# A change to a kernel

A Trainium2 kernel in raw Bass. Each change is traced through the code before it is run; then its result is given, and at the end why.

## The inputs

From the reference program:

~~~python
D_MODEL = 2048
BATCH = 1
SEQ = 256
DEPTH = 1
DEC_BATCH = 1
DEC_SEQ = 32
PAST_LEN = 128
CHUNK = 64
D_CONV = 1024
CONV_WIDTH = 31
N_HEADS = 16
N_KV_HEADS = 4
HEAD_DIM = 64
GROUP = N_HEADS // N_KV_HEADS
D_ATTN = N_HEADS * HEAD_DIM
KV_DIM = N_KV_HEADS * HEAD_DIM
D_MIX = D_CONV + D_ATTN
IN_COLS = 2 * D_CONV + D_ATTN + 2 * KV_DIM
ROT_DIM = HEAD_DIM // 4
ROPE_THETA = 500000.0
WINDOW = 128
WINDOW_CHUNKS = WINDOW // CHUNK
N_MEM = 256
MEM_HEADS = 4
MEM_HEAD_DIM = 128
D_MEM = MEM_HEADS * MEM_HEAD_DIM
PEER_HEADS = 8
N_KEYS = 128
N_EXPERTS = N_KEYS * N_KEYS
PEER_DK = 256
PEER_TOPK = 16
PEER_BLOCK = 256
EPS = 1e-6
NEG = -1e30
kernel_name = "hymba_conformer_swa_peer_stream_step"
~~~

The reference program's inputs, by name, type and shape:

~~~text
x_prompt: float32 [1, 256, 2048]
x_sample: float32 [1, 32, 2048]
mem_prompt: float32 [1, 256, 2048]
cache_conv: float32 [1, 1, 30, 1024]
cache_swa_k: float32 [1, 1, 128, 4, 64]
cache_swa_v: float32 [1, 1, 128, 4, 64]
cache_mem_k: float32 [1, 1, 256, 4, 128]
cache_mem_v: float32 [1, 1, 256, 4, 128]
norm_mix_g: float32 [1, 2048]
w_in: float32 [1, 2048, 3584]
conv_dw_w: float32 [1, 31, 1024]
conv_dw_b: float32 [1, 1024]
conv_ln_g: float32 [1, 1024]
conv_ln_b: float32 [1, 1024]
swa_sinks: float32 [1, 16]
w_out: float32 [1, 2048, 2048]
norm_cross_g: float32 [1, 2048]
norm_mem_g: float32 [1, 2048]
w_cq: float32 [1, 2048, 512]
w_ck: float32 [1, 2048, 512]
w_cv: float32 [1, 2048, 512]
w_co: float32 [1, 512, 2048]
norm_ffn_g: float32 [1, 2048]
peer_wq: float32 [1, 2048, 2048]
peer_subkeys: float32 [1, 8, 2, 128, 128]
peer_u: float32 [1, 16384, 2048]
peer_v: float32 [1, 16384, 2048]
norm_final_g: float32 [2048]
~~~

## The kernel

This version passes the check below. Parts that the changes do not touch are left out, as marked.

~~~python
from contextlib import ExitStack, contextmanager
import concourse.bass as bass
import numpy as np
from concourse import mybir
F32 = mybir.dt.float32
F32R = mybir.dt.float32r
U32 = mybir.dt.uint32
ALU = mybir.AluOpType
ACT = mybir.ActivationFunctionType
AX = mybir.AxisListType
ds = bass.ds
P = 128
D = 2048
DT = D // P
NP_, NS = 256, 32
N = NP_ + NS
MEM = 256
CONV = 1024
CT = CONV // P
TAPS = 31
HIST = TAPS - 1
XW = HIST + NP_ + HIST + NS
YW = XW - HIST
S0 = HIST + NP_
HD = 64
CHUNK = 64
# ... lines 27 to 35 left out
GLU0, VKQ0, MEM0, OUT0, CQ0, CO0, PQ0, U0, V0 = 0, 16, 28, 36, 52, 56, 60, 76, 204
SLOTS = V0 + 128
RAW = 4
AHEAD = 2
MEM_K0, MEM_STEP = 0, 4
MEM_PARTS = 8 * DT // MEM_STEP
MEM_TWICE = 12
CONV_VKQ = 3
LN_K0 = 6
SILU_K = {13: (0, 4), 15: (4, 8)}
# ... lines 46 to 51 stand in the diff
CO_NEXT = {8: 2, 11: 3}
NA = 32
NU = NP_ - NA
UNITS, HEADS = 18, 8
GROUP = P // NA
GROUPS = HEADS // GROUP
# ... lines 58 to 70 left out
EXP = {n + 1: p for n, p in TOP.items()}
GATES = {n + 2: p for n, p in TOP.items()}
# ... lines 73 to 80 left out
A_CHUNK = 4
# ... lines 82 to 92 left out
C_ID, C_ONE, C_IOTA, C_ROT, C_COS, C_SIN, C_TOK = 0, 128, 256, 384, 512, 800, 1088
# ... lines 94 to 102 left out
        self.eng, self.sem, self.n, self.it = eng, sem, 0, 0
    def done(self, ins, by=1):
        ins.then_inc(self.sem, by)
        self.n += by
    def wait(self, back=0):
        self.eng.wait_ge(self.sem, self.it + self.n - back)
# ... lines 109 to 115 left out
def swa_units():
    units = []
    for g in range(4):
        lo, t0 = HD * (g % 2), 4 * (g // 2)
        for c in range(4):
            k0, k1 = max(0, c - 2) * CHUNK, (c + 1) * CHUNK
# ... lines 122 to 127 left out
        units.append(dict(kind="sample", g=g, lo=lo, t0=t0, q0=NP_, nq=NS, subs=1, rows=P, nk=WINDOW + NS,
                          pieces=[(0, P, 5), (P, NS, 4)], sink=8 + g))
    return units
def build(nc, dr):
    swa = swa_units()
    ctx = ExitStack()
    with ctx:
        def sb(where, name, shape, dt=F32):
            return where.enter_context(nc.sbuf_tensor(name, shape, dt))
        def sem(name):
            return ctx.enter_context(nc.semaphore(name))
# ... lines 139 to 151 left out
        with ExitStack() as o:
            raw = sb(o, "raw", [P, RAW, DT, P])
        wl = sb(ctx, "wl", [P, RAW, DT, P], F32R)
        with ExitStack() as o:
            memsq, memT = sb(o, "memsq", [P, DT, MEM]), sb(o, "memT", [P, DT, MEM])
# ... lines 157 to 168 left out
        with e:
# ... lines 170 to 181 left out
            with ExitStack() as o:
                kvT = sb(o, "kvT", [P, 4, N])
# ... lines 184 to 188 left out
            with ExitStack() as o:
                sb(o, "over_B", [P, 2 * DT * N])
                with ExitStack() as o1:
                    xg = sb(o1, "xg", [P, DT, N])
# ... lines 193 to 254 left out
        with v:
            sb(v, "over_ring", [P, 3 * D])
            hin, hin_a = sb(v, "hin", [P, BLK, NU]), sb(v, "hin_a", [P, BLK, NA])
            gin = sb(v, "gin", [P, BLK, NP_])
            ah = sb(v, "ah", [P, 2, BLK, NP_], F32R)
            sb(v, "over_hbg", [P, 64])
            al = sb(v, "al", [P, 2, BLK, NP_], F32R)
        acc = ctx.enter_context(nc.psum_tensor("acc", [P, 4, 512], F32))
        mis = ctx.enter_context(nc.psum_tensor("mis", [P, 4, 512], F32))
        ident, ones, iota = cst[:, C_ID:C_ID + P], cst[:, C_ONE:C_ONE + P], cst[:, C_IOTA:C_IOTA + P]
# ... lines 265 to 267 left out
        banks = [[tile[:, c, :] for c in range(DC)] for tile in (acc, mis)]
        spare = hT[:].rearrange("p a n -> p (a n)")
        part3, sres = spare[0:NS, 0:D], spare[0:NS, D:2 * D]
        ssq, sroot, srstd, stmp = sqt[:, 0:16], sqt[:, 16:20], sqt[:, 20:24], sqt[:, 24:28]
        def bcast(ap, n, axis):
            return ap.unsqueeze(axis).broadcast_to(list(ap.shape[:axis]) + [n] + list(ap.shape[axis:]))
        const_in, par_in = sem("const_in"), sem("par_in")
# ... lines 275 to 281 stand in the diff
        split_hi, split_lo = sem("split_hi"), sem("split_lo")
        sq_done, sq_used = sem("sq_done"), sem("sq_used")
        stat_done, root_done, rstd_done = sem("stat_done"), sem("root_done"), sem("rstd_done")
        pool_own, dve_own = sem("pool_own"), sem("dve_own")
        gate_done, sig_done, sgr_done = sem("gate_done"), sem("sig_done"), sem("sgr_done")
        hist_in, cache_in, conv_dve = sem("hist_in"), sem("cache_in"), sem("conv_dve")
        hist_zero, eps_ready, early_out, top_ready = sem("hist_zero"), sem("eps_ready"), sem("early_out"), sem("top_ready")
        vt_done, vt_out = sem("vt_done"), sem("vt_out")
        rot_done, rope_done = sem("rot_done"), sem("rope_done")
# ... lines 291 to 323 left out
        def swa_scores(k, un):
            lo, t0, g = un["lo"], un["t0"], un["g"]
            rows = slice(lo, lo + HD)
            if un["kind"] == "prompt":
                k0, nk = un["keys"]
# ... lines 329 to 334 left out
        def swa_value(un, j, n):
            a, ln, tile = un["pieces"][n]
            return (mis[un["lo"]:un["lo"] + HD, 3, P * j:P * j + P], vtok[0:ln, tile, HD * un["g"]:HD * un["g"] + HD],
                    probT[0:ln, 2 * n + j, :])
        def swa_result(un):
            rows, t = slice(un["lo"], un["lo"] + HD), 8 + un["t0"]
            src = mis[rows, 3, 0:4 * un["nq"]].rearrange("p (t q) -> p t q", t=4)
            at = (rows, slice(t, t + 4), slice(un["q0"], un["q0"] + un["nq"]))
# ... lines 343 to 347 left out
        SWA = dict(units=swa, sems=sw, scores=swa_scores, value=swa_value, result=swa_result, scale=HD ** -0.5)
        block = ctx.enter_context(nc.Block())
        @block.sync
        def _(sp):
            sp.dma_start(par[:], dr["par"]).then_inc(par_in, 16)
            for n in range(4):
                sp.dma_start(hT[:, 4 * n:4 * n + 4, :], dr["xT"][:, 4 * n:4 * n + 4, :]).then_inc(x_in[n], 16)
                if n == 0:
                    sp.dma_start(raw[:, 0], dr["w_mix"][0]).then_inc(raw_in[0], 16)
            sp.dma_start(raw[:, 1], dr["w_mix"][1]).then_inc(raw_in[1], 16)
            sp.dma_start(cst[:], dr["cst"]).then_inc(const_in, 16)
            for s in range(2, RAW):
                sp.dma_start(raw[:, s], dr["w_mix"][s]).then_inc(raw_in[s], 16)
            def stream(name, base, start, n_iters):
                with sp.Fori(start, n_iters) as i:
                    for s in range(4):
                        sp.wait_ge(slot_used, slot_no(base, i, s) - RAW + 1)
                        sp.dma_start(raw[:, s], dr[name][4 * i + s]).then_inc(raw_in[s], 16)
            stream("w_mix", GLU0, 1, 5)
            sp.wait_ge(slot_used, VKQ0)
# ... lines 368 to 372 left out
            for b in range(NBLK):
                if b % 4 == 0:
                    sp.wait_ge(slot_used, MEM0 + b // 4 + 1)
                    s = b // 4
                    sp.dma_start(raw[:, s], dr["w_mem"][4 + s]).then_inc(raw_in[s], 16)
# ... lines 378 to 391 left out
            for n in range(120, 128):
                sp.wait_ge(slot_used, U0 + n - RAW + 1)
                sp.dma_start(raw[:, n % 4], dr["u"][n]).then_inc(raw_in[n % 4], 16)
# ... lines 395 to 408 left out
            def v_iteration(i, last):
                for s in range(16):
                    b = 2 * i + s // 8
                    sp.wait_ge(slot_used, slot_no(V0, i, s, 16) - RAW + 1)
                    sp.dma_start(raw[:, s % 4], dr["v"][16 * i + s]).then_inc(raw_in[s % 4], 16)
# ... lines 414 to 429 left out
            sp.wait_ge(slot_used, V0)
# ... lines 431 to 440 left out
        def _(act):
            def hi_next(base, i, s, stride=4):
                n = s + AHEAD
                act.wait_ge(raw_in[n % 4], 16 * (base // 4 + (stride // 4) * i + n // 4 + 1))
                act.activation(wh[:, n % 4], raw[:, n % 4], ACT.Copy).then_inc(hi_done, 1)
            def split(dst, src, gain):
                act.activation(dst, src, ACT.Copy, scale=gain).then_inc(split_hi, 1)
            def one(ap):
                return ap.rearrange("p a n -> p (a n)")
            def norm_root(n, src, which, count, cols=N):
                act.wait_ge(which, count)
                if n:
                    act.wait_ge(rstd_done, n)
                act.activation(root[:, 0:cols], src[:, 0:cols], ACT.Sqrt, bias=eps[:, 0:1], scale=1.0 / D).then_inc(root_done, 1)
            act.wait_ge(par_in, 16)
            for t in range(DT):
                if t % 4 == 0:
                    act.wait_ge(x_in[t // 4], 16)
                if t == 4:
                    act.wait_ge(raw_in[0], 16)
                    act.activation(wh[:, 0], raw[:, 0], ACT.Copy).then_inc(hi_done, 1)
                split(xh[:, t, :], hT[:, t, :], par[:, Q_GMIX + t:Q_GMIX + t + 1])
            act.wait_ge(raw_in[1], 16)
            act.activation(wh[:, 1], raw[:, 1], ACT.Copy).then_inc(hi_done, 1)
            def glu_iteration(i, first=False, last=False):
                for s in range(4):
                    if not (last and s >= 4 - AHEAD):
                        hi_next(GLU0, i, s)
                    if last:
                        for t in range(4 * s, 4 * s + 4):
                            act.activation(xg[:, t, :], hT[:, t, :], ACT.Copy, scale=par[:, Q_GMIX + t:Q_GMIX + t + 1]).then_inc(xg_ready, 1)
                    if first and s == 0:
                        act.wait_ge(eps_ready, 1)
                        norm_root(0, mis[:, 2], sq_used, 8)
# ... lines 475 to 481 left out
            act.wait_ge(lo_done, VKQ0)
            act.sem_inc(hi_done, OUT0 - VKQ0)
            for n in range(4):
                at = slice(4 * n, 4 * n + 4)
                act.wait_ge(mem_in[n], 16)
                act.activation(memsq[:, at, :], memT[:, at, :], ACT.Square).then_inc(mem_sq, 1)
                act.wait_ge(mem_sq, n + 1)
# ... lines 489 to 499 stand in the diff
                    if k in hooks:
                        hooks[k]()
                    if 0 <= k - 3 < n:
                        un = units[k - 3]
                        act.wait_ge(S["turned"], k - 2)
                        if k >= 4:
                            act.wait_ge(S["value"], k - 3)
                        R = un["rows"]
                        for m, (a, ln, _) in enumerate(un["pieces"]):
                            last = act.activation(probT[0:ln, 2 * m:2 * m + un["subs"], 0:R],
                                                  mis[0:ln, 2, 256 * m:256 * m + P * un["subs"]].rearrange("p (j r) -> p j r", r=P)[:, :, 0:R], ACT.Copy)
                        last.then_inc(S["turnout"], 1)
                    if 0 <= k - 4 < n:
                        act.wait_ge(S["value"], k - 3)
                        dh, _, src = A["result"](units[k - 4])
                        act.activation(dh, src, ACT.Copy).then_inc(S["valhi"], 1)
                    if k < n:
                        un, r = units[k], k % 2
                        R = un["rows"]
                        act.wait_ge(S["negmax"], k + 1)
                        if k >= 3:
                            act.wait_ge(S["turned"], k - 2)
                        for j in range(un["subs"]):
                            last = act.activation(prob[0:R, k % 3, 256 * j:256 * j + un["nk"]], mis[0:R, r, 256 * j:256 * j + un["nk"]], ACT.Exp,
                                                  bias=small[0:R, r, 2 + j:3 + j], scale=A["scale"], accum_out=small[0:R, r, 6 + j:7 + j])
                        if A is SWA:
                            last = act.activation(small[:, r, 8:8 + un["subs"]], small[:, r, 4:4 + un["subs"]], ACT.Exp)
                        last.then_inc(S["prob"], 1)
            def ln_squares():
# ... lines 529 to 533 left out
            def ln_rootf():
                act.wait_ge(ln_var, 1)
                act.activation(root[:], acc[:, 1, 0:N], ACT.Sqrt, bias=eps[:, 0:1], scale=1.0 / CONV).then_inc(ln_root, 1)
            def conv_silu(t0, t1):
                act.wait_ge(ln_scaled, 1)
                for t in range(t0, t1):
                    act.activation(y[:, t, :], y[:, t, :], ACT.Silu, bias=par[:, Q_LB + t:Q_LB + t + 1],
                                   scale=par[:, Q_LG + t:Q_LG + t + 1]).then_inc(silu_done, 1)
            def conv_hi(t0, t1):
# ... lines 543 to 553 stand in the diff
                act.activation(mvtok[:, :, 2 * P * h:2 * P * h + 2 * P], mis[:, h, :].rearrange("p (m c) -> p m c", m=2),
                               ACT.Copy).then_inc(vt_out, 1)
            act.wait_ge(split_lo, DT + CT)
            act.wait_ge(slot_used, OUT0)
            act.wait_ge(early_out, 16 * 7)
            with act.Fori(0, 4) as i:
                for s in range(4):
                    hi_next(OUT0, i, s)
                    act.wait_ge(acc_free, slot_no(OUT0, i, s) + 5)
                    split(one(bh[:, ds(4 * i + s, 1), :]), one(hT[:, ds(4 * i + s, 1), :]), par[:, ds(Q_GCROSS + 4 * i + s, 1)])
            def cross_exp(h):
# ... lines 565 to 568 left out
                for t, (rows, src) in enumerate(((P, mis[:, 0, 0:MEM]), (P, mis[:, 0, MEM:2 * MEM]), (NS, sample_bank(h)[0:NS, 0:MEM]))):
                    last = act.activation(cprob[0:rows, r, MEM * t:MEM * t + MEM], src, ACT.Exp, bias=small[0:rows, r, 3 + t:4 + t],
                                          scale=P ** -0.5, accum_out=small[0:rows, r, 6 + t:7 + t])
                last.then_inc(cr["prob"], 1)
            def cross_turnout(h):
# ... lines 574 to 576 left out
                act.activation(probT[:].rearrange("p a b -> p (a b)"), mis[:, 2, :], ACT.Copy)
                act.activation(probS[:].rearrange("p a b -> p (a b)"), sample_bank(h)[:, MEM:MEM + 2 * NS], ACT.Copy).then_inc(cr["turnout"], 1)
            def cross_hi(h):
                act.wait_ge(cr["value"], h + 1)
                act.activation(ch[:, h, :], mis[:, 3, 0:N], ACT.Copy).then_inc(cr["valhi"], 1)
# ... lines 582 to 626 left out
            def normal_hi():
                for j in range(DT):
                    if j % 4 == 0:
# ... lines 630 to 632 left out
                        else:
                            act.wait_ge(slot_used, U0)
                    split(xuh[:, j, :], xn[:, j, 0:NU], par[:, Q_GFFN + j:Q_GFFN + j + 1])
            def pq_scores(i, s):
# ... lines 637 to 640 left out
                act.activation(stok[rows, SAMPLE_UNIT + h // 4, s % 2, :], mis[rows, s % 2, 2 * P:3 * P], ACT.Copy).then_inc(pq_out, 1)
# ... lines 642 to 651 left out
            def gelu_of(it_before):
                act.wait_ge(acc_free, slot_no(U0, it_before, 3) + 5)
# ... lines 654 to 667 left out
            def half_evac(q):
                act.wait_ge(slot_used, U0 + 2 * q + 2)
                if q >= 2:
                    act.wait_ge(acc_free, U0 + 2 * q + 2)
                c = 2 * (q % 2)
                act.activation(hsum[:, q % 2], acc[:, c:c + 2, NU:2 * NU], ACT.Copy).then_inc(half_out, 1)
            act.sem_inc(gelu_done, 1)
            def row_evac(to, c, count):
                if c == 0:
                    act.wait_ge(xrow_turned, count)
                act.activation(to[:, 512 * c:512 * c + 512], mis[:, c, :], ACT.Copy).then_inc(xrow_out, 1)
            def hst_evac(s):
                if s == 0:
                    act.wait_ge(hst_turned, 1)
                act.activation(hst[0:NS, 512 * s:512 * s + 512], mis[0:NS, s, :], ACT.Copy).then_inc(hst_copied, 1)
            def four_times(count):
                act.wait_ge(xs_ready, count)
                act.activation(xs4[:], bcast(xs[:], P // NS, 2), ACT.Copy).then_inc(xs4_ready, 1)
            def gelu_a(c):
                at = slice(A_CHUNK * c, A_CHUNK * c + A_CHUNK)
                act.wait_ge(dot_a_done, A_CHUNK * c + A_CHUNK)
                act.activation(hs_a[:, 1, at], hs_a[:, 0, at], ACT.Gelu).then_inc(gelu_a_done, 1)
# ... lines 690 to 715 left out
            def act_hi(b, r):
                act.wait_ge(prod_done, b + 1)
                act.activation(ah[:, r], gin[:], ACT.Copy).then_inc(ah_done, 1)
# ... lines 719 to 746 left out
            act.wait_ge(slot_used, V0)
# ... lines 748 to 755 left out
        def _(dve):
            own = Own(dve, dve_own)
            def lo_next(base, i, s, stride=4):
                n = s + AHEAD
                dve.wait_ge(hi_done, slot_no(base, i, s, stride) + AHEAD + 1)
                dve.tensor_tensor(wl[:, n % 4], raw[:, n % 4], wh[:, n % 4].bitcast(F32), ALU.subtract).then_inc(lo_done, 1)
            def slot_ready(base, i, s, stride=4):
                dve.wait_ge(slot_used, slot_no(base, i, s, stride) + 1)
# ... lines 764 to 768 left out
            def norm_recip(n, src, cols=N):
                r, t = rstd[:, RSTD[n], 0:cols], root[:, 0:cols]
                dve.wait_ge(root_done, n + 1)
                own.done(dve.reciprocal(r, t))
                own.wait(0)
                own.done(dve.tensor_scalar(t, src[:, 0:cols], 1.0 / D, EPS, ALU.mult, ALU.add))
                for _ in range(2):
                    own.wait(0)
                    own.done(dve.tensor_tensor(t, t, r, ALU.mult))
                own.wait(0)
                own.done(dve.tensor_scalar(t, t, -0.5, 1.5, ALU.mult, ALU.add))
                own.wait(0)
                dve.tensor_tensor(r, r, t, ALU.mult).then_inc(rstd_done, 1)
                dve.wait_ge(rstd_done, n + 1)
            dve.sem_inc(acc_free, 4)
# ... lines 784 to 786 left out
            for t in range(DT):
                if t == 4:
                    dve.wait_ge(hi_done, 1)
                    dve.tensor_tensor(wl[:, 0], raw[:, 0], wh[:, 0].bitcast(F32), ALU.subtract).then_inc(lo_done, 1)
                split(xl[:, t, :], hT[:, t, :], par[:, Q_GMIX + t:Q_GMIX + t + 1], xh[:, t, :], t + 1)
            dve.wait_ge(hi_done, 2)
            dve.tensor_tensor(wl[:, 1], raw[:, 1], wh[:, 1].bitcast(F32), ALU.subtract).then_inc(lo_done, 1)
            def conv(ct, first, n0, n1):
                for n in range(n0, n1):
                    a = n % 2
                    if n == 31:
                        own.wait(0)
                        dve.tensor_tensor(one(y[:, ds(ct, 1), 0:NP_]), cacc[:, 0, 0:NP_], cacc[:, 1, 0:NP_], ALU.add)
                        dve.tensor_tensor(one(y[:, ds(ct, 1), NP_:N]), cacc[:, 0, S0:YW], cacc[:, 1, S0:YW], ALU.add).then_inc(conv_dve, 1)
# ... lines 801 to 813 left out
            def glu_iteration(i, with_conv, first=False, last=False):
                for s in range(4):
# ... lines 816 to 820 left out
                    if s % 2 == 0:
                        if not (first and s == 0):
                            dve.wait_ge(sig_done, 2 * i + s // 2)
                        dve.tensor_tensor(gsb[:, 0, :], acc[:, s, 0:N], rstd[:, 1, :], ALU.mult).then_inc(gate_done, 1)
                        dve.wait_ge(gate_done, 2 * i + s // 2 + 1)
                        dve.sem_inc(acc_free, 1)
                    else:
                        dve.wait_ge(sgr_done, 2 * i + s // 2 + 1)
                        ct = 2 * i + s // 2
                        dve.tensor_tensor(one(glu[:, ds(ct, 1), HIST:HIST + NP_]), acc[:, s, 0:NP_], gsb[:, 2, 0:NP_], ALU.mult)
                        dve.tensor_tensor(one(glu[:, ds(ct, 1), HIST + S0:XW]), acc[:, s, NP_:N], gsb[:, 2, NP_:N], ALU.mult).then_inc(acc_free, 1)
# ... lines 832 to 835 left out
            dve.wait_ge(acc_free, GLU0 + 8)
# ... lines 837 to 839 left out
            for i in (2, 3):
                dve.wait_ge(acc_free, GLU0 + 4 + 4 * i)
                glu_iteration(i, True, last=i == 3)
            dve.sem_inc(lo_done, OUT0 - VKQ0)
            dve.wait_ge(acc_free, VKQ0 + 4)
            def vkq(n):
                s = n % 4
                slot_ready(VKQ0, 0, n)
                if n < 4:
                    dve.tensor_tensor(kvT[:, s, :], acc[:, s, 0:N], rstd[:, 1, :], ALU.mult).then_inc(acc_free, 1)
                else:
# ... lines 851 to 865 stand in the diff
                ops = [bank[:, 0:N], sin, cos, sqt[:]]
                parts = [[kvT[:, 2 + j, :]] + ops] if j < 2 else list(q_parts(j - 2, *ops))
                dve.wait_ge(rot_done, n + 1)
                if n:
                    dve.wait_ge(rope_done, n)
                for x, other, sn, cs, tmp in parts:
                    own.done(dve.tensor_tensor(tmp, other, sn, ALU.mult))
                    own.done(dve.tensor_tensor(x, x, cs, ALU.mult))
                own.wait(0)
# ... lines 875 to 882 stand in the diff
                    if k in hooks:
                        hooks[k]()
                    if 0 <= k - 4 < n:
                        dve.wait_ge(S["valhi"], k - 3)
                        dh, dl, src = A["result"](units[k - 4])
                        dve.tensor_tensor(dl, src, dh.bitcast(F32), ALU.subtract).then_inc(S["vallo"], 1)
                    if k < n:
                        un, r = units[k], k % 2
                        R, m = un["rows"], un["subs"]
                        dve.wait_ge(S["score"], k + 1)
                        if k >= 2:
                            dve.wait_ge(S["prob"], k - 1)
                            dve.wait_ge(S["norm"], k - 1)
                        src = mis[0:R, r, :].rearrange("p (j c) -> p j c", j=2)[:, 0:m, 0:un["nk"]]
                        own.done(dve.tensor_reduce(small[0:R, r, 0:m], src, AX.X, ALU.max))
                        own.wait(0)
                        if A is SWA:
                            c = un["sink"]
                            own.done(dve.scalar_tensor_tensor(small[:, r, 2:2 + m], small[:, r, 0:m], -A["scale"], negsink[:, c:c + m], ALU.mult, ALU.min))
                            own.wait(0)
                            dve.tensor_tensor(small[:, r, 4:4 + m], small[:, r, 2:2 + m], sinks[:, c:c + m], ALU.add).then_inc(S["negmax"], 1)
                        else:
                            dve.tensor_scalar(small[0:R, r, 2:2 + m], small[0:R, r, 0:m], -A["scale"], None, ALU.mult).then_inc(S["negmax"], 1)
                    if 0 <= k - 1 < n:
                        un, r = units[k - 1], (k - 1) % 2
                        R, m = un["rows"], un["subs"]
                        dve.wait_ge(S["prob"], k)
                        tot = small[0:R, r, 6:6 + m]
                        if A is SWA:
                            own.done(dve.tensor_tensor(tot, tot, small[0:R, r, 8:8 + m], ALU.add))
                            own.wait(0)
                        own.done(dve.reciprocal(small[0:R, r, 10:10 + m], tot))
                        own.wait(0)
                        for j in range(m):
                            p = prob[0:R, (k - 1) % 3, 256 * j:256 * j + un["nk"]]
                            last = dve.tensor_scalar(p, p, small[0:R, r, 10 + j:11 + j], None, ALU.mult)
                        last.then_inc(S["norm"], 1)
            def ln_center():
                dve.wait_ge(ln_stat, 1)
                dve.tensor_scalar(sqt[:], acc[:, 0, 0:N], 1.0 / CONV, None, ALU.mult).then_inc(ln_mean, 1)
                dve.wait_ge(ln_mean, 1)
                dve.tensor_tensor(y[:], y[:], bcast(sqt[:], CT, 1), ALU.subtract).then_inc(ln_mean, 1)
            def ln_scale():
# ... lines 926 to 929 left out
                dve.tensor_tensor(y[:], y[:], bcast(sqsum[:], CT, 1), ALU.mult).then_inc(ln_scaled, 1)
            def conv_lo(t0, t1):
                for t in range(t0, t1):
                    dve.wait_ge(split_hi, DT + t + 1)
                    dve.tensor_tensor(xl[:, t, :], y[:, t, :], xh[:, t, :].bitcast(F32), ALU.subtract).then_inc(split_lo, 1)
            dve.wait_ge(rope_done, ROPE_EARLY)
# ... lines 936 to 943 stand in the diff
                if k - 1 in CONV_HI_K:
                    conv_lo(*CONV_HI_K[k - 1])
            def mem_evac(m):
                slot_ready(MEM0, 0, m)
                dve.tensor_tensor(mkvT[:, m, :], acc[:, 2 + m % 2, 0:MEM], rstd[:, 0, 0:MEM], ALU.mult).then_inc(acc_free, 1)
            def out_lo(n):
                lo_next(OUT0, 0, n - AHEAD)
            steps = {k: lambda k=k: early(k) for k in range(MEM_K0 + 21)}
            attention(SWA, {**steps, LN_K0 + 1: lambda: (ln_center(), early(LN_K0 + 1)), LN_K0 + 6: lambda: (ln_scale(), early(LN_K0 + 6)),
                            21: lambda: out_lo(0), 23: lambda: out_lo(1)})
            with dve.Fori(0, 4) as i:
                for s in range(4):
# ... lines 956 to 958 left out
                    dve.tensor_tensor(t, t, acc[:, s, 0:N], ALU.add).then_inc(acc_free, 1)
                    dve.wait_ge(acc_free, slot_no(OUT0, i, s) + 5)
                    split(one(bl[:, ds(4 * i + s, 1), :]), t, par[:, ds(Q_GCROSS + 4 * i + s, 1)],
                          one(bh[:, ds(4 * i + s, 1), :]), DT + CT + 4 * i + s + 1)
            def cross_query(h):
                slot_ready(CQ0, 0, h)
                dve.tensor_tensor(qcT[:, h, :], acc[:, h, 0:N], rstd[:, 0, :], ALU.mult).then_inc(acc_free, 1)
# ... lines 966 to 986 left out
            def co_sum(m):
# ... lines 988 to 991 left out
                dve.tensor_tensor(hT[:, m, :], hT[:, m, :], co_bank(m), ALU.add).then_inc(co_free, 1)
# ... lines 993 to 1019 left out
            for m in range(DT):
                co_sum(m)
                if 8 <= m < 12:
                    dve.wait_ge(co_free, m + 1)
                    dve.sem_inc(acc_free, 1)
# ... lines 1025 to 1029 left out
            def pq(i, first):
                for s in range(4):
# ... lines 1032 to 1042 left out
                    dve.tensor_tensor(qp[:, s % 2, :], acc[:, s, 0:N], rstd[:, 1, :], ALU.mult).then_inc(acc_free, 1)
# ... lines 1044 to 1089 left out
            def u_evac(q):
# ... lines 1091 to 1095 left out
                dve.tensor_tensor(hbg[:, c:c + 2, :], acc[:, c:c + 2, 0:NU], hsum[:, q % 2], ALU.add).then_inc(acc_free, 2)
# ... lines 1097 to 1108 left out
            def sample_picks():
                dve.scalar_tensor_tensor(eidx[:].rearrange("p (a r) -> p a r", a=2), gij[:, 1, SAMPLE_UNIT:UNITS, :], float(NKEYS),
                                         gij[:, 2, SAMPLE_UNIT:UNITS, :], ALU.mult, ALU.add).then_inc(eidx_ready, 1)
                own.wait(0)
                own.done(dve.tensor_copy(gsp[:].rearrange("p (a r) -> p a r", a=2), gij[:, 0, SAMPLE_UNIT:UNITS, :]))
            def head_cells(pair):
# ... lines 1115 to 1124 left out
                dve.scalar_tensor_tensor(cell[:, t, h:h + 2], blk[:], float((P - 1) * BLK * NP_), cellf[:], ALU.mult, ALU.add).then_inc(cells_ready, 1)
                if t == 1:
                    own.done(dve.tensor_copy(own_rows[:, 0, h:h + 2], expert[:, t, h:h + 2]))
                    own.wait(0)
                    dve.tensor_scalar(own_rows[:, 1, h:h + 2], expert[:, t, h:h + 2], float(NA), cst[:, C_TOK + 2:C_TOK + 3],
                                      ALU.mult, ALU.add).then_inc(own_ready, 1)
# ... lines 1131 to 1227 left out
            def product(b):
                dve.wait_ge(hg_in, 80 * (b + 1))
                dve.tensor_tensor(gin[:, :, 0:NU], hin[:], gin[:, :, 0:NU], ALU.mult)
                dve.tensor_tensor(gin[:, :, NU:NP_], hin_a[:], gin[:, :, NU:NP_], ALU.mult).then_inc(prod_done, 1)
# ... lines 1232 to 1236 left out
            def pick_add(g):
# ... lines 1238 to 1245 left out
                dve.scalar_tensor_tensor(xrow[:], ring[:, g % 2, :], asp[:, g:g + 1], xrow[:], ALU.mult, ALU.add).then_inc(vsum_done, 1)
            def sample_sum(n):
# ... lines 1248 to 1254 left out
                if n < 4:
                    other = (sres, ring[0:NS, 0, :], ring[0:NS, 1, :], part3)[n]
                    dve.tensor_tensor(xrow[0:NS, :], xrow[0:NS, :], other, ALU.add).then_inc(part_sum, 1)
# ... lines 1258 to 1303 left out
            for n, t in enumerate((1, 0)):
                dve.wait_ge(fin_sq, DC * n + DC)
                dve.tensor_reduce(ssq[:, 12 + t:13 + t], ssq[:, DC * t:DC * t + DC], AX.X, ALU.add).then_inc(fin_sum, 1)
                dve.wait_ge(fin_sum, n + 1)
                final_rstd(t, P)
                for c in range(DC):
                    at = slice(512 * c, 512 * c + 512)
                    dve.scalar_tensor_tensor(yout[:, t, at], banks[t][c], srstd[:, t:t + 1], gfb[:, at], ALU.mult, ALU.mult).then_inc(y_ready, 1)
        @block.tensor
        def _(pe):
# ... lines 1314 to 1325 left out
            def slot(base, i, s, mh, ml, cols=N, before=None, stride=4, freed=None):
                g = slot_no(base, i, s, stride)
                pe.wait_ge(lo_done, g + 1)
                pe.wait_ge(acc_free, g + 1)
                product(acc[:, s % 4, 0:cols], (s % 4, lambda j: j), lambda j: mh[:, j, 0:cols], lambda j: ml[:, j, 0:cols],
                        DT, before, freed).then_inc(slot_used, 1)
            def u_slot(i, s, first=False):
                g = slot_no(U0, i, s)
                pe.wait_ge(lo_done, g + 1)
                pe.wait_ge(acc_free, g + 1)
                for j in range(DT):
                    if first:
                        pe.wait_ge(split_lo, 3 * DT + CT + j + 1)
                    pe.matmul(acc[:, s, 0:2 * NU], wh[:, s, j, :], xu[:, j, 0:2 * NU], start=(j == 0), stop=False)
                    ins = pe.matmul(acc[:, s, 0:NU], wl[:, s, j, :], xuh[:, j, :], start=False, stop=(j == DT - 1))
                ins.then_inc(slot_used, 1)
            def squares(n0, bank, cols):
                for c in range(8):
                    n = n0 + c
                    pe.wait_ge(sq_done, n + 1)
                    for j in range(2):
                        ins = pe.matmul(mis[:, bank, 0:cols], ones, sqb[:, n % 2, j, 0:cols], start=(c == 0 and j == 0), stop=(c == 7 and j == 1))
                    ins.then_inc(sq_used, 1)
            slot(GLU0, 0, 0, xh, xl, before=lambda j: pe.wait_ge(split_lo, j + 1))
            pe.wait_ge(const_in, 16)
            squares(0, 2, N)
            for s in range(1, 4):
                slot(GLU0, 0, s, xh, xl)
# ... lines 1354 to 1380 stand in the diff
                if j < 2:
                    ins = pe.matmul(bank[:, 0:N], rotm, kvT[:, 2 + j, :], start=True, stop=True)
                else:
# ... lines 1384 to 1405 stand in the diff
                    for f in fill.get(k, ()):
                        f()
                    if 0 <= k - 2 < n:
                        un, r = units[k - 2], (k - 2) % 3
                        R = un["rows"]
                        pe.wait_ge(S["norm"], k - 1)
                        if k >= 3:
                            pe.wait_ge(S["turnout"], k - 2)
                        for m, (a, ln, _) in enumerate(un["pieces"]):
                            for j in range(un["subs"]):
                                ins = pe.transpose(mis[0:ln, 2, 256 * m + P * j:256 * m + P * j + R],
                                                   prob[0:R, r, 256 * j + a:256 * j + a + ln], ident[0:R, 0:R])
                        ins.then_inc(S["turned"], 1)
                    if 0 <= k - 3 < n:
                        un = units[k - 3]
                        pe.wait_ge(S["turnout"], k - 2)
                        if k >= 4:
                            pe.wait_ge(S["vallo"], k - 3)
                        np_ = len(un["pieces"])
                        for j in range(un["subs"]):
                            for m in range(np_):
                                out, vals, pt = A["value"](un, j, m)
# ... lines 1428 to 1434 stand in the diff
                pe.wait_ge(ln_added, 2)
# ... lines 1436 to 1444 stand in the diff
                    pe.wait_ge(acc_free, MEM0 + m + 3)
                for j in range(MEM_STEP * part, MEM_STEP * part + MEM_STEP):
                    if m == 0 and j % 4 == 0:
                        pe.wait_ge(mem_ready, j // 4 + 1)
                    ins = pe.matmul(acc[:, 2 + m % 2, 0:MEM], raw[:, m % 4, j, :], memT[:, j, :], start=(j == 0), stop=(j == DT - 1))
                if part == 3:
                    ins.then_inc(slot_used, 1)
            fill = {k: [lambda k=k: turn(ROPE_EARLY + k)] for k in range(10 - ROPE_EARLY)}
            for n in range(MEM_PARTS):
                fill.setdefault(MEM_K0 + mem_step(n), []).append(lambda n=n: mem_part(n // 4, n % 4))
            attention(SWA, {LN_K0 - 1: lambda: pe.wait_ge(rope_done, 10), LN_K0: ln_sum, LN_K0 + 4: ln_varf}, fill)
            pe.wait_ge(acc_free, OUT0 + 4)
            for h in range(2):
                for m in range(2):
                    for j in range(2):
                        ins = pe.transpose(mis[:, h, 256 * m + P * j:256 * m + P * j + P], mkvT[:, 4 + 2 * h + j, P * m:P * m + P], ident)
                ins.then_inc(vt_done, 1)
            pe.wait_ge(split_lo, DT + CT)
# ... lines 1463 to 1466 left out
            def total(bank):
                pe.matmul(mis[:, bank, 0:N], ones, sqsum[:], start=True, stop=True).then_inc(stat_done, 1)
            def cross_scores(h):
                pe.wait_ge(acc_free, CQ0 + h + 5)
                if h == 0:
                    pe.wait_ge(vt_out, 6)
# ... lines 1473 to 1477 left out
                pe.matmul(sample_bank(h)[0:NS, 0:MEM], qcT[:, h, NP_:N], smkT[:, h, :], start=True, stop=True).then_inc(cr["score"], 1)
# ... lines 1479 to 1501 left out
            def co_part(m, heads):
# ... lines 1503 to 1508 left out
                if heads[-1] == MH - 1:
                    ins.then_inc(co_done if m % 4 < 3 else slot_used, 1)
            def in_query0(j):
                pe.wait_ge(split_lo, DT + CT + j + 1)
# ... lines 1513 to 1560 left out
            def normed(j):
                pe.wait_ge(split_lo, 2 * DT + CT + j + 1)
# ... lines 1563 to 1575 left out
            def scores(i, s, first):
                pe.wait_ge(acc_free, slot_no(PQ0, i, s) + 5)
# ... lines 1578 to 1584 left out
                pe.matmul(mis[rows, s % 2, 2 * P:3 * P], qp[:, s % 2, NP_:N], keys, start=True, stop=True).then_inc(pq_score, 1)
# ... lines 1586 to 1617 left out
            def residual():
                pe.wait_ge(hst_copied, 4)
                for t in (1, 0):
                    for d in range(DT):
                        if t == 0 and d % 4 == 0:
                            pe.wait_ge(acc_free, V0 + 1 + d // 4)
# ... lines 1624 to 1627 left out
            def v_iteration(i, last=False):
                for s in range(16):
# ... lines 1630 to 1650 left out
                    ins.then_inc(slot_used, 1)
# ... lines 1652 to 1656 left out
        def _(pool):
# ... lines 1658 to 1670 left out
            with pool.Fori(0, 4) as i:
                for s in range(2):
                    n = 2 * i + s
                    pool.wait_ge(sig_done, n + 1)
                    pool.wait_ge(acc_free, GLU0 + 4 + 2 * n)
                    if s == 0:
                        pool.wait_ge(rstd_done, 1)
                    pool.tensor_tensor(gsb[:, 2, :], gsb[:, 1, :], rstd[:, 1, :], ALU.mult).then_inc(sgr_done, 1)
            pool.wait_ge(acc_free, VKQ0 + 4)
            pool.wait_ge(hist_zero, 1)
# ... lines 1681 to 1686 stand in the diff
                    own.wait(0)
                own.done(pool.tensor_tensor(sqsum[:], y[:, 0, :] if t == 1 else sqsum[:], y[:, t, :], ALU.add))
            pool.wait_ge(slot_used, MEM0)
            pool.dma_start(ckT[:], dr["ckT"]).then_inc(cache_in, 16)
            pool.dma_start(vtok[:, 5, :], dr["cv"]).then_inc(cache_in, 16)
            pool.memset(zero[:], 0.0).then_inc(zeroed, 1)
            pool.wait_ge(conv_dve, CT)
            own.wait(0)
            pool.tensor_tensor(sqsum[:], sqsum[:], y[:, CT - 1, :], ALU.add).then_inc(ln_added, 1)
            pool.wait_ge(rope_done, ROPE.index(1) + 1)
            pool.dma_start(dr["nkv_p"], kvT[:, 0:4, P:NP_]).then_inc(early_out, 16)
            pool.dma_start(dr["nkv_s"], kvT[:, 0:4, NP_:N]).then_inc(early_out, 16)
            pool.wait_ge(cache_in, 32)
            pool.dma_start(dr["nk_old"], ckT[:, :, NS:WINDOW]).then_inc(early_out, 16)
            pool.dma_start(dr["nv_old"], vtok[NS:WINDOW, 5, :]).then_inc(early_out, 16)
            for c in range(1, 4):
                pool.wait_ge(ln_sq, c + 1)
                if c == 1:
                    own.done(pool.tensor_tensor(sqacc[:], sqb[:, 0], sqb[:, 1], ALU.add))
# ... lines 1706 to 1715 left out
            pool.wait_ge(acc_free, OUT0 + 4)
# ... lines 1717 to 1719 left out
            with pool.Fori(0, 4) as i, own.loop(i, 0, 4, 8):
                for s in range(4):
                    t = one(hT[:, ds(4 * i + s, 1), :])
                    pool.wait_ge(acc_free, slot_no(OUT0, i, s) + 5)
# ... lines 1724 to 1731 left out
            pool.wait_ge(slot_used, CO0)
            pool.dma_start(skT[:], dr["skT"]).then_inc(sk_in, 16)
            for m in range(DT):
# ... lines 1735 to 1739 left out
                pool.tensor_tensor(sqsum[:], sqsum[:], (sqt, root)[m % 2][:], ALU.add).then_inc(co_sq_used, 1)
            pool.wait_ge(co_sq_used, DT)
            pool.sem_inc(sq_done, 1)
            pool.wait_ge(slot_used, PQ0)
            pool.wait_ge(rstd_done, 4)
            for a in range(4):
                pool.tensor_tensor(xn[:, 4 * a:4 * a + 4, :], hT[:, 4 * a:4 * a + 4, 0:NP_], bcast(rstd[:, 1, 0:NP_], 4, 1), ALU.mult).then_inc(xn_ready, 1)
# ... lines 1747 to 1820 left out
def tiles(x):
# ... lines 1822 to 1911 left out
~~~

## The check

Each version is built for the chip and then run in the instruction-level simulator with its race detector on. The run must end, and the outputs must be finite and agree with the reference within bounds. A version can fail by a data race, a semaphore race, a deadlock, NaN or inf, wrong values, a read of memory that it has not written, or a refusal by the build. The simulator fills memory that was never written with NaN and refuses most reads of bytes that still belong to an earlier tile. The race detector takes semaphore waits and drains, with what follows from them, as order. Queue order serves between TensorE's matmuls and transposes, except in the row-tile case below; on another engine it does not order a compute instruction's write after an earlier compute instruction's read, whatever the distance. It also counts as data races, when nothing orders them, two engines on one PSUM bank and 32-partition quadrant, reads included; two matmuls from different row tiles of one tiling mode into one bank and quadrant; and two Pool instructions in which different Q7 cores both read or both write the same 16 partitions, the cores being counted from each operand's start partition. A wait on an engine's compute instruction covers its earlier compute instructions. Most reads of SBUF or PSUM bytes last written under another tensor's name are refused, padding included.

## Change 1, to the kernel above

~~~diff
--- before.py
+++ after.py
@@ -46,6 +46,10 @@
 CONV_HI_K = {14: (0, 2), 16: (2, 4), 17: (4, 6), 18: (6, 8)}
 ROPE = (0, 2, 3, 4, 5, 1, 6, 7, 8, 9)
 ROPE_EARLY = 5
+VKQ_TURN = {4: 0, 6: 1, 7: 2, 8: 3, 9: 4}
+VKQ_ROPE = {5: 0, 7: 1, 8: 2, 9: 3, 10: 4}
+VKQ_CONV = (16, 16, 16, 16, 16, 12, 16, 12, 12, 12, 12, 4)
+MEM_STAT, MEM_RECIP = 8, 10
 RSTD = (1, 0, 0, 1, 0)
 XROW_IT, HST_IT, TURN_S = 29, 30, 1
 XROW_EVAC, HST_EVAC = 4 * XROW_IT + TURN_S + 1, 4 * HST_IT + TURN_S + 1
@@ -275,7 +279,7 @@
         mem_in = [sem(f"mem_in{n}") for n in range(4)]
         x_in = [sem(f"x_in{n}") for n in range(4)]
         xg_ready = sem("xg_ready")
-        mem_sq, mem_ready, mem_stat = sem("mem_sq"), sem("mem_ready"), sem("mem_stat")
+        mem_sq, mem_ready, mem_stat, mem_added = sem("mem_sq"), sem("mem_ready"), sem("mem_stat"), sem("mem_added")
         raw_in = [sem(f"raw_in{n}") for n in range(RAW)]
         hi_done, lo_done, slot_used = sem("hi_done"), sem("lo_done"), sem("slot_used")
         acc_free = sem("acc_free")
@@ -489,11 +493,12 @@
                 for m in range(4 * n, 4 * n + 4):
                     ins = act.activation(memT[:, m, :], memT[:, m, :], ACT.Copy, scale=par[:, Q_GMEM + m:Q_GMEM + m + 1])
                 ins.then_inc(mem_ready, 1)
-            for n, (bank, ln, tiles) in enumerate(((0, P, (0, 2)), (1, P, (2, 3)), (2, CHUNK, (3, 4)), (3, NS, (4, 5)))):
+            norm_root(1, mis[:, 3], mem_stat, 1, MEM)
+            for n, (bank, at, ln, tiles) in enumerate(((2, 0, P, (0, 2)), (3, 0, P, (2, 3)), (3, 256, CHUNK, (3, 4)), (1, 0, NS, (4, 5)))):
                 act.wait_ge(vt_done, 1 + n)
                 nt = tiles[1] - tiles[0]
                 act.activation(vtok[0:ln, tiles[0]:tiles[1], :],
-                               mis[0:ln, bank, 0:256 * nt].rearrange("p (t c) -> p t c", t=nt), ACT.Copy).then_inc(vt_out, 1)
+                               mis[0:ln, bank, at:at + 256 * nt].rearrange("p (t c) -> p t c", t=nt), ACT.Copy).then_inc(vt_out, 1)
             def attention(A, hooks):
                 S, units, n = A["sems"], A["units"], len(A["units"])
                 for k in range(n + 4):
@@ -543,11 +548,9 @@
                 for t in range(t0, t1):
                     act.wait_ge(silu_done, t + 1)
                     act.activation(xh[:, t, :], y[:, t, :], ACT.Copy).then_inc(split_hi, 1)
-            def mem_root():
-                norm_root(1, acc[:, 1], mem_stat, 1, MEM)
             def out_hi(n):
                 hi_next(OUT0, 0, n - AHEAD)
-            attention(SWA, {MEM_K0: mem_root, LN_K0 + 2: ln_squares, LN_K0 + 5: ln_rootf, **{k: lambda t=t: conv_silu(*t) for k, t in SILU_K.items()},
+            attention(SWA, {LN_K0 + 2: ln_squares, LN_K0 + 5: ln_rootf, **{k: lambda t=t: conv_silu(*t) for k, t in SILU_K.items()},
                             **{k: lambda t=t: conv_hi(*t) for k, t in CONV_HI_K.items()}, 20: lambda: out_hi(0), 21: lambda: out_hi(1)})
             for h in range(2):
                 act.wait_ge(vt_done, 5 + h)
@@ -851,15 +854,16 @@
                     for dst, src, r in q_parts(n - 4, acc[:, s, 0:N], rstd[:, 1, :]):
                         ins = dve.tensor_tensor(dst, src, r, ALU.mult)
                     ins.then_inc(acc_free, 1)
-                steps = 32 * (CT - CONV_VKQ)
-                for m in range(steps * n // 12, steps * (n + 1) // 12):
+                for m in range(sum(VKQ_CONV[:n]), sum(VKQ_CONV[:n + 1])):
                     conv(CONV_VKQ + m // 32, False, m % 32, m % 32 + 1)
+                if n in VKQ_ROPE:
+                    rope(VKQ_ROPE[n])
+                if n == MEM_RECIP:
+                    norm_recip(1, mis[:, 3], MEM)
             def q_parts(t, *others):
                 yield [qch[:, :, ds(t, 1), :].rearrange("p c a q -> p (c a) q")] + [
                     o[:, 0:NP_].rearrange("p (c q) -> p c q", q=CHUNK) for o in others]
                 yield [one(qsm[:, ds(t, 1), :])] + [o[:, NP_:N] for o in others]
-            for n in range(12):
-                vkq(n)
             def rope(n):
                 j = ROPE[n]
                 bank = mis[:, n % 2, :] if n < ROPE_EARLY else acc[:, 0, :]
@@ -875,8 +879,8 @@
                 for x, other, sn, cs, tmp in parts:
                     ins = dve.tensor_tensor(x, x, tmp, ALU.add)
                 ins.then_inc(rope_done, 1)
-            for n in range(ROPE_EARLY):
-                rope(n)
+            for n in range(12):
+                vkq(n)
             def attention(A, hooks):
                 S, units, n = A["sems"], A["units"], len(A["units"])
                 for k in range(n + 4):
@@ -936,8 +940,6 @@
             def early(k):
                 if k < 10 - ROPE_EARLY:
                     rope(ROPE_EARLY + k)
-                if k == MEM_K0 + 1:
-                    norm_recip(1, acc[:, 1], MEM)
                 for m in range(8):
                     if k == MEM_K0 + mem_step(4 * m + 3) + 1:
                         mem_evac(m)
@@ -1354,27 +1356,12 @@
             with pe.Fori(1, 4) as i:
                 for s in range(4):
                     slot(GLU0, i, s, xh, xl)
-            for n in range(12):
-                pe.wait_ge(raw_in[n % 4], 16 * (VKQ0 // 4 + n // 4 + 1))
-                pe.wait_ge(acc_free, VKQ0 + n + 1)
-                for j in range(DT):
-                    if n == 0 and j % 4 == 0:
-                        pe.wait_ge(xg_ready, j + 4)
-                    ins = pe.matmul(acc[:, n % 4, 0:N], raw[:, n % 4, j, :], xg[:, j, :], start=(j == 0), stop=(j == DT - 1))
-                ins.then_inc(slot_used, 1)
-            pe.wait_ge(rstd_done, 1)
-            pe.wait_ge(acc_free, VKQ0 + 4 + 12)
-            for n, (bank, starts, ln) in enumerate(((0, (0, P), P), (1, (CHUNK,), P), (2, (P + CHUNK,), CHUNK), (3, (NP_,), NS))):
-                for a, k0 in enumerate(starts):
-                    for j in range(2):
-                        ins = pe.transpose(mis[0:ln, bank, 256 * a + P * j:256 * a + P * j + P], kvT[:, j, k0:k0 + ln], ident)
-                ins.then_inc(vt_done, 1)
             def turn(n):
                 j = ROPE[n]
-                if n < 2:
-                    pe.wait_ge(vt_out, 1 + n)
-                elif n < ROPE_EARLY:
-                    pe.wait_ge(rope_done, n - 1)
+                if n < ROPE_EARLY:
+                    pe.wait_ge(acc_free, VKQ0 + 4 + 2 + j + 1)
+                    if n >= 2:
+                        pe.wait_ge(rope_done, n - 1)
                 else:
                     pe.wait_ge(rope_done, n)
                 bank = mis[:, n % 2, :] if n < ROPE_EARLY else acc[:, 0, :]
@@ -1384,22 +1371,42 @@
                     pe.matmul(bank[:, 0:NP_], rotm, qch[:, :, j - 2, :], start=True, stop=True)
                     ins = pe.matmul(bank[:, NP_:N], rotm, qsm[:, j - 2, :], start=True, stop=True)
                 ins.then_inc(rot_done, 1)
-            for n in range(2):
-                turn(n)
-            pe.wait_ge(mem_sq, 4)
-            for m in range(DT):
-                ins = pe.matmul(acc[:, 1, 0:MEM], ones, memsq[:, m, :], start=(m == 0), stop=(m == DT - 1))
-            ins.then_inc(mem_stat, 1)
-            for n in range(2, ROPE_EARLY):
-                turn(n)
+            for n in range(12):
+                pe.wait_ge(raw_in[n % 4], 16 * (VKQ0 // 4 + n // 4 + 1))
+                pe.wait_ge(acc_free, VKQ0 + n + 1)
+                for j in range(DT):
+                    if n == 0 and j % 4 == 0:
+                        pe.wait_ge(xg_ready, j + 4)
+                    ins = pe.matmul(acc[:, n % 4, 0:N], raw[:, n % 4, j, :], xg[:, j, :], start=(j == 0), stop=(j == DT - 1))
+                ins.then_inc(slot_used, 1)
+                if n in VKQ_TURN:
+                    turn(VKQ_TURN[n])
+                if n == MEM_STAT:
+                    pe.wait_ge(mem_added, 1)
+                    for m in range(4):
+                        ins = pe.matmul(mis[:, 3, 0:MEM], ones, memsq[:, m, :], start=(m == 0), stop=(m == 3))
+                    ins.then_inc(mem_stat, 1)
+            pe.wait_ge(rstd_done, 2)
+            pe.wait_ge(rope_done, ROPE_EARLY)
+            for bank, at, starts, ln in ((2, 0, (0, P), P), (3, 0, (CHUNK,), P), (3, 256, (P + CHUNK,), CHUNK), (1, 0, (NP_,), NS)):
+                for a, k0 in enumerate(starts):
+                    for j in range(2):
+                        c = at + 256 * a + P * j
+                        ins = pe.transpose(mis[0:ln, bank, c:c + P], kvT[:, j, k0:k0 + ln], ident)
+                ins.then_inc(vt_done, 1)
+            pe.wait_ge(acc_free, VKQ0 + 4 + 12)
             def attention(A, hooks, fill):
                 S, units, n = A["sems"], A["units"], len(A["units"])
                 for k in range(n + 3):
                     if k in hooks:
                         hooks[k]()
                     if k < n:
+                        if k == 1:
+                            pe.wait_ge(vt_out, 4)
                         if k >= 2:
                             pe.wait_ge(S["prob"], k - 1)
+                        if units[k]["kind"] == "sample":
+                            pe.wait_ge(cache_in, 32)
                         for out, q, keys in A["scores"](k, units[k]):
                             ins = pe.matmul(out, q, keys, start=True, stop=True)
                         ins.then_inc(S["score"], 1)
@@ -1428,7 +1435,6 @@
                                 ins = pe.matmul(out, vals, pt, start=(m == 0), stop=(m == np_ - 1))
                         ins.then_inc(S["value"], 1)
             def ln_sum():
-                pe.wait_ge(rstd_done, 2)
                 pe.wait_ge(ln_added, 1)
                 pe.matmul(acc[:, 0, 0:N], ones, sqsum[:], start=True, stop=True).then_inc(ln_stat, 1)
             def ln_varf():
@@ -1436,9 +1442,6 @@
                 for j in range(2):
                     ins = pe.matmul(acc[:, 1, 0:N], ones, sqacc[:, j, :], start=(j == 0), stop=(j == 1))
                 ins.then_inc(ln_var, 1)
-            pe.wait_ge(rope_done, ROPE_EARLY)
-            pe.wait_ge(vt_out, 4)
-            pe.wait_ge(cache_in, 32)
             def mem_part(m, part):
                 if part == 0:
                     pe.wait_ge(raw_in[m % 4], 16 * (MEM0 // 4 + m // 4 + 1))
@@ -1681,6 +1684,15 @@
             pool.wait_ge(hist_in, 16)
             pool.dma_start(dr["nconv_p"], glu[:, :, NP_:NP_ + HIST]).then_inc(early_out, 16)
             pool.dma_start(dr["nconv_s"], glu[:, :, XW - HIST:XW]).then_inc(early_out, 16)
+            for n in range(1, 4):
+                pool.wait_ge(mem_sq, n + 1)
+                if n > 1:
+                    own.wait(0)
+                ins = pool.tensor_tensor(memsq[:, 0:4, :], memsq[:, 0:4, :], memsq[:, 4 * n:4 * n + 4, :], ALU.add)
+                if n < 3:
+                    own.done(ins)
+                else:
+                    ins.then_inc(mem_added, 1)
             for t in range(1, CT - 1):
                 pool.wait_ge(conv_dve, t + 1)
                 if t > 1:
~~~

### Trace

1. The hunks, in order.
   - Constants: `VKQ_TURN`, `VKQ_ROPE`, `VKQ_CONV`, `MEM_STAT, MEM_RECIP = 8, 10`.
   - New semaphore `mem_added`.
   - ACT: `norm_root(1, mis[:, 3], ...)` comes before the four V copies. These now read bank 2, bank 3 at 0, bank 3 at 256 and bank 1.
   - ACT: the `mem_root` hook is dropped.
   - DVE: `vkq(n)` takes its conv counts from a table, runs `rope(0..4)` inside, and runs `norm_recip(1, mis[:, 3], MEM)` at n = 10. The separate rope loop and the later `norm_recip` go.
   - PE: `turn` for n < 5 waits on `acc_free`. Turns and the memory statistic go inside the 12-slot loop, and the V transposes follow with new banks.
   - PE attention: `vt_out` 4 is waited at k = 1 and `cache_in` at sample units. The earlier waits before it and the one in `ln_sum` go.
   - Pool: three adds fold `memsq` into its first four tiles.

2. Conv counts. Do the pieces still make five whole channel tiles? 16·5 = 80, +12 = 92, +16 = 108, +48 = 156, +4 = 160, and 32·(8−3) = 160. The prefix sums partition 0..159, so the order of `conv` calls is unchanged. Closed.

3. Turns against evacuation: can turn and rope wait on each other for ever?
   - With `acc_free` seeded at 4 and 16 GLU slots, it stands at 20 before `vkq(0)`. Turn 0 has j = 0, reads `kvT[:, 2]` and waits for 16+4+2+0+1 = 23, which is the count after `vkq(2)`. That is the right evacuation.
   - Turn 1 has j = 2 and waits for 25, after `vkq(4)`, which writes the first q tile. PE reaches it after slot 6, and `vkq(4)` needs only slot 4.
   - Turn 2 (after slot 7, j = 3) needs 26 and `rope_done` 1. Rope 0 is in `vkq(5)`.
   - Turn 3 (after slot 8) needs 27 and `rope_done` 2. Rope 1 is in `vkq(7)`, which needs slot 7 and `rot_done` 2, both already issued.
   - Turn 4 (after slot 9) needs 28 and `rope_done` 3. Rope 2 is in `vkq(8)`, whose slot 8 is issued.
   - Rope 3 in `vkq(9)` and rope 4 in `vkq(10)` follow turns already issued. No cycle appears in the printed waits.

4. Rope banks. Turns alternate mis banks 0 and 1. Turn n waits for `rope_done` ≥ n−1, so rope n−2 has finished reading the bank that turn n writes. DVE reads the other bank meanwhile. Closed.

5. The memory statistic. Is the sum over 16 tiles preserved?
   - ACT squares four tiles per `mem_sq` step. Pool waits for `mem_sq` 2, 3 and 4 and adds tiles 4–7, 8–11 and 12–15 into 0–3. The first add also reads tiles 0–3, covered by `mem_sq` 2.
   - The second and third adds come after `own.wait(0)` on the one before. The last add increments `mem_added`; PE waits for 1 and multiplies tiles 0–3 by `ones`. All 16 tiles are counted.
   - The operands are SBUF fp32, legal for GpSimd, and every one starts at the same partition, so each core stays with its own 16 partitions.
   - Pool's printed waits before this are on `acc_free` VKQ0+4, `hist_zero` and `hist_in`, none depending on slot 8. Lines 801 to 813 of conv are left out; nothing printed ties them to this.

6. Root and reciprocal. PE writes `mis[:, 3, 0:256]` and increments `mem_stat`. ACT waits for it, and for `rstd_done` 1, before writing `root`. `root_done` becomes 2, and DVE at n = 10 waits for 2, then reads bank 3 and writes `rstd[:, 0]`. `rstd_done` becomes 2. PE gets from slot 8 to slot 11 with the evacuations it needs (slot 11 wants `acc_free` 28), so the chain moves.

7. PE's V transposes wait for `rstd_done` 2 and `rope_done` 5. Bank 3 was last read by DVE's `norm_recip`, covered by the first wait; ACT's read came before `root_done`. Bank 1 was last read by rope 3, covered by the second. Bank 2 held the statistics of the first norm, finished before `rstd_done` 1. `kvT` tiles 0 and 1 were written in `vkq(0)` and `vkq(1)`, earlier DVE instructions than the waited one. So entry to the group is ordered.

8. Inside the group, is each copy apart from the next transposes?
   - PE runs, with no wait between groups: group 0 into bank 2; group 1 into `mis[0:128, 3, 0:256]`, `vt_done` 2; group 2 (ln = 64) into `mis[0:64, 3, 256:512]`, `vt_done` 3; group 3 into bank 1, rows 0–31.
   - ACT at n = 1 does `act.wait_ge(vt_done, 1 + n)`, that is 2, and reads `mis[0:128, 3, 0:256]`.
   - Group 2 on PE has no wait for `vt_out`, and ACT's read waits only for group 1. So PE writes bank 3, partitions 0–63, while ACT may be reading bank 3, partitions 0–127. The columns are disjoint, but quadrants 0 and 1 are shared.
   - Does disjointness in columns help? The PSUM page of the Trainium skill states that two engines on one bank and quadrant collide even at disjoint columns, and the check counts the same.
   - Could another semaphore give the order? The only waits on PE between group 1 and group 2 would be inside the printed loop, and it holds only transposes and `then_inc(vt_done, 1)`. `acc_free` comes after the loop. In the earlier version each of the four groups had its own bank, so this pair is new. The suspicion holds.

9. The other pairs in the group. Group 0 in bank 2 and group 3 in bank 1 share no bank with their neighbours. ACT's n = 2 copy waits for `vt_done` 3, after which PE writes bank 1 only, then acc. Only the bank-3 pair is bare.

10. Attention. k = 0 uses mis bank 0, free after rope 4 by `rope_done` 5. k = 1 uses bank 1 and waits for `vt_out` 4, so ACT has copied it. Bank 2 (turned probabilities, first at k = 2) and bank 3 (values, at k = 3) come after that wait. `ln_sum` losing `rstd_done` 2 is covered by the wait before the transposes. The prompt units do not need the cache printed for tile 5, and sample units wait for `cache_in` 32 before their scores.

11. Weighing. The deadlock question, the conv counts and the folded sum close. The bank-3 pair does not: ACT's second V copy and PE's third transpose group touch one bank and two common quadrants, with no semaphore between them on any schedule. It comes before any output is compared, and the race detector counts it whatever the values. The forecast is a PSUM bank conflict reported as a data race.

Verdict before the run: it fails with a data race (chance of passing: 4 in 100).

### Result

The version failed with a data race.

~~~text
PsumBankConflict: PSUM bank conflict (core 0): Activation READ(mis) and the earlier PE WRITE(mis) both use PSUM bank 7, partitions 0-31, and nothing orders them: the earlier instruction is PE instruction #997 and engine Activation is only synchronized with PE instructions through #995.
Prior Instruction I-7313 :  PE Matmult out=[dt.float32@mis_set+1920:[[2048, 64], [1, 128]]] in=[dt.float32@cst_set:[[1091, 128], [1, 128]], dt.float32@kvT_set+480:[[1152, 128], [1, 64]]] start_tensor_calc=True stop_tensor_calc=True is_transpose=True tile_size=(128, 64) tile_position=(0, 0)  update:S[vt_done]++1
Current Instruction I-826 : ACT Activation wait:S[vt_done]>=2 out=[dt.float32@vtok_set+512:[[1536, 128], [1, 256]]] in=[dt.float32@mis_set+1536:[[2048, 128], [1, 256]], 0, 1, 0] func=ActivationFunctionType.Copy  update:S[vt_out]++1
~~~

## Trying a fix

Step 8 found this: bank 7 is `mis` bank 3 behind four `acc` banks; PE #997 at 1920 is group 2's second transpose, and Activation's copy at 1536 waits only for `vt_done` 2. That copy must wait for 3, since both transpose groups share its bank.

~~~diff
--- before.py
+++ after.py
@@ -496,5 +496,5 @@
             norm_root(1, mis[:, 3], mem_stat, 1, MEM)
             for n, (bank, at, ln, tiles) in enumerate(((2, 0, P, (0, 2)), (3, 0, P, (2, 3)), (3, 256, CHUNK, (3, 4)), (1, 0, NS, (4, 5)))):
-                act.wait_ge(vt_done, 1 + n)
+                act.wait_ge(vt_done, 3 if n == 1 else 1 + n)
                 nt = tiles[1] - tiles[0]
                 act.activation(vtok[0:ln, tiles[0]:tiles[1], :],
~~~

At count 3 both bank-3 groups have finished, and PE then writes bank 1 while ACT reads bank 3; attention's later writes there follow `vt_out` 4. PE waits for no `vt_out` between the groups, so the later wait cannot close a cycle, and the counts stay the same. A second fault may hide behind this one, in left-out parts of the conv, of the rope or of the memory that `memsq` shares, but the printed orders hold. Chance of passing: 86 in 100.

The patched version passed the check.

The run confirms that waiting for `vt_done` 3 removes the reported conflict and that the check finds no second fault behind it; the patched version was not run on a chip. The patch cures the fault. It gives up only the overlap of ACT's second V copy with PE's third transpose group, and keeps the rest of the change. A wait on PE for `vt_out` 2 before that group would also mend it.

## Why change 1 failed

The deciding rule is that two engines may not access one PSUM bank and 32-partition quadrant without order, even at different columns. It comes from the check and from the PSUM page of the Trainium skill. Before the change, a separate bank for each transpose group protected these lines. On a chip, overlapping accesses raise `PSUM_COLLISION` and mostly give the reader wrong data, so harm follows if the two overlap in time (not run).

The trace in hindsight. The forecast was right, and step 8 decided it.

Step 9 is false: "after which PE writes bank 1 only, then acc". After the transposes PE also issues the k = 0 scores, into mis bank 0, before `vt_out` 4 is waited at k == 1; step 10 says so itself. That is still not bank 3. Step 5's list of Pool's printed waits is short: the printed loop before them also waits on `sig_done`, `acc_free` and `rstd_done`, none of which depends on slot 8 either.

The counts in steps 2, 3 and 6 recount correctly: 160, 23 to 28, and 28. Step 5 (conv), step 7 (first norm's reader of bank 2) and step 10 (prompt pieces) lean on left-out lines. The patched version, which changes only this wait, settles those doubts for the check.

To carry over. When a change puts two groups of PE writes into one PSUM bank and quadrant, check that another engine's access to the first group's columns is ordered against the second group's writes too: either that engine waits for those writes, or PE waits for that engine before it issues them.
